# A change to a kernel

A Trainium2 kernel in raw Bass. Each change is traced through the code before it is run; then its result is given, and at the end why.

## The inputs

From the reference program:

~~~python
D_MODEL = 1024
BATCH = 1
SEQ = 512
DEPTH = 2
CHUNK = 64
HEAD_DIM = 64
NORM_EPS = 1e-6
D_FF = 2816
A_HEADS = 4
A_LEFT_CHUNKS = 8
A_REL_PAST = 128
A_REL_SIZE = CHUNK + A_REL_PAST
B_HEADS = 4
B_CONV = 4
C_Q_HEADS = 8
C_KV_HEADS = 2
C_WINDOW = 128
C_WINDOW_CHUNKS = C_WINDOW // CHUNK
ROPE_THETA = 10000.0
N_BRANCH = 3
N_ADA = 9
A_W = A_HEADS * HEAD_DIM
B_W = B_HEADS * HEAD_DIM
C_QW = C_Q_HEADS * HEAD_DIM
C_KVW = C_KV_HEADS * HEAD_DIM
IN_SIZES = (A_W, A_W, A_W, 3 * B_W, B_W, B_HEADS, B_HEADS, C_QW, C_KVW, C_KVW, N_BRANCH * D_MODEL)
IN_TOTAL = 3 * A_W + 4 * B_W + 2 * B_HEADS + C_QW + 2 * C_KVW + N_BRANCH * D_MODEL
F32 = jnp.float32
kernel_name = 'hybrid_chunk_causal_encoder_block'
_drawn_inputs = setup_inputs
def setup_inputs(seed: int = 0) -> dict:
    key = jax.random.key(seed)
    ks = jax.random.split(key, 24)
    def nrm(k, shape, scale):
        return jax.random.normal(k, shape, jnp.float32) * scale
    def gain(k, shape):
        return 1.0 + 0.05 * jax.random.normal(k, shape, jnp.float32)
    dt = jnp.exp(jax.random.uniform(ks[12], (DEPTH, B_HEADS), jnp.float32, math.log(1e-3), math.log(1e-1)))
    return {
        'x': nrm(ks[0], (BATCH, SEQ, D_MODEL), 1.0),
        'c': nrm(ks[1], (BATCH, D_MODEL), 1.0),
        'ada_w': nrm(ks[2], (DEPTH, D_MODEL, N_ADA * D_MODEL), 0.5 * D_MODEL ** -0.5),
        'ada_b': nrm(ks[3], (DEPTH, N_ADA * D_MODEL), 0.1),
        'ffn1_norm_g': gain(ks[4], (DEPTH, D_MODEL)),
        'ffn1_w_in': nrm(ks[5], (DEPTH, D_MODEL, 2 * D_FF), D_MODEL ** -0.5),
        'ffn1_w_out': nrm(ks[6], (DEPTH, D_FF, D_MODEL), D_FF ** -0.5),
        'mix_norm_g': gain(ks[7], (DEPTH, D_MODEL)),
        'mix_w_in': nrm(ks[8], (DEPTH, D_MODEL, IN_TOTAL), D_MODEL ** -0.5),
        'a_rel_bias': nrm(ks[9], (DEPTH, A_HEADS, A_REL_SIZE), 0.5),
        'b_conv_w': nrm(ks[10], (DEPTH, B_CONV, 3 * B_W), B_CONV ** -0.5),
        'b_a_log': jnp.log(jax.random.uniform(ks[11], (DEPTH, B_HEADS), jnp.float32, 1.0, 16.0)),
        'b_dt_bias': dt + jnp.log(-jnp.expm1(-dt)),
        'b_norm_g': gain(ks[13], (DEPTH, HEAD_DIM)),
        'c_sinks': nrm(ks[14], (DEPTH, C_Q_HEADS), 1.0),
        'w_up_a': nrm(ks[15], (DEPTH, A_W, D_MODEL), A_W ** -0.5),
        'w_up_b': nrm(ks[16], (DEPTH, B_W, D_MODEL), B_W ** -0.5),
        'w_up_c': nrm(ks[17], (DEPTH, C_QW, D_MODEL), C_QW ** -0.5),
        'mix_w_out': nrm(ks[18], (DEPTH, D_MODEL, D_MODEL), D_MODEL ** -0.5),
        'ffn2_norm_g': gain(ks[19], (DEPTH, D_MODEL)),
        'ffn2_w_in': nrm(ks[20], (DEPTH, D_MODEL, 2 * D_FF), D_MODEL ** -0.5),
        'ffn2_w_out': nrm(ks[21], (DEPTH, D_FF, D_MODEL), D_FF ** -0.5),
        'final_norm_g': gain(ks[22], (D_MODEL,)),
    }
def setup_inputs(seed=0):
    import zlib
    import numpy as np
    out = dict(_drawn_inputs(seed))
    spreads = {}
    factors = {'ffn1_norm_g': 5.019,
     'mix_norm_g': 3.318,
     'a_rel_bias': 3.478,
     'b_norm_g': 6.765,
     'c_sinks': 46.651,
     'ffn2_norm_g': 5.062}
    for name, (base, spread) in spreads.items():
        noise = np.random.default_rng([zlib.crc32(name.encode()), seed]).standard_normal(out[name].shape)
        drawn = base * np.exp(spread * noise) if base else spread * noise
        out[name] = jnp.asarray(drawn.astype(out[name].dtype))
    for name, factor in factors.items():
        out[name] = (out[name] * factor).astype(out[name].dtype)
    return out
~~~

## The kernel

This version passes the check below. Parts that the changes do not touch are left out, as marked.

~~~python
from contextlib import ExitStack
import numpy as np
import concourse.bass as bass
from concourse import mybir
F32 = mybir.dt.float32
F32R = mybir.dt.float32r
ALU = mybir.AluOpType
ACT = mybir.ActivationFunctionType
AX = mybir.AxisListType
P = 128
D_MODEL, SEQ, DEPTH = 1024, 512, 2
CHUNK, HEAD = 64, 64
D_FF = 2816
EPS = 1e-6
KD = D_MODEL // P
TT = SEQ // P
NCH = SEQ // CHUNK
F_HALF = (12, 10)
KMAX = max(F_HALF)
ADA_FIRST, ADA_LAYER, ADA_MAIN = 16, 72, 56
ADA_LOTS = KD
RAW = 4
UNITS = 180
# ... lines 24 to 40 left out
HALF = CHUNK // 2
# ... lines 42 to 46 left out
    def __init__(self, sem, per_layer, credit=0):
        self.sem, self.per_layer, self.credit = sem, per_layer, credit
    def at(self, layer, n):
        return layer * self.per_layer + (n + self.credit)
def encoder_kernel(nc, a, out):
    ctx = ExitStack()
    with ctx:
        base = [16512]
        def place(name, shape, dt, at=None):
# ... lines 56 to 69 left out
        wh = place("wh", [P, 2, KMAX * P], F32R)
        wl = place("wl", [P, 2, KMAX * P], F32R)
# ... lines 72 to 78 left out
        final_g = place("final_g", [P, KD], F32)
# ... lines 80 to 82 left out
        gate_eff = place("gate_eff", [P, KD], F32)
        ident = place("ident", [P, P], F32)
        ones_mean = place("ones_mean", [P, P], F32)
        eps = place("eps", [P, 3], F32)
# ... lines 87 to 107 left out
        root_tok = place("root_tok", [P, TT], F32)
        rstd_tok = place("rstd_tok", [P, TT], F32)
# ... lines 110 to 113 left out
        ssq = place("ssq", [P, SEQ], F32)
        sq = place("sq", [P, 2, SEQ], F32)
# ... lines 116 to 118 left out
        hh = place("hh", [P, KMAX, SEQ], F32R, A0)
        hl = place("hl", [P, KMAX, SEQ], F32R, A0 + KMAX * 2048)
# ... lines 121 to 154 left out
        PS = ctx.enter_context(nc.psum_tensor("PS", [P, 8, SEQ], F32))
# ... lines 156 to 159 left out
        def sig(name, per_layer=0, credit=0):
            return Signal(ctx.enter_context(nc.semaphore(name)), per_layer, credit)
        arrived = [sig(f"arrived{j}", 16 * UNITS // RAW) for j in range(RAW)]
        hi_ready = sig("hi_ready", UNITS, RAW)
        lo_ready = sig("lo_ready", UNITS, RAW)
        unit_done = sig("unit_done", UNITS, 2)
# ... lines 166 to 192 left out
        norm_mm = sig("norm_mm", 3)
        rstd_mm = sig("rstd_mm", 3)
        root_done = sig("root_done", 3)
        rstd_done = sig("rstd_done", 3)
# ... lines 197 to 202 left out
        hl_done = sig("hl_done", 44)
        x_done = sig("x_done", 40, 2)
        sq_done = sig("sq_done", 24)
        ssq_done = sig("ssq_done", 18)
# ... lines 207 to 277 left out
        o_lo = sig("o_lo", 8)
        sig_done = sig("sig_done", 8)
        merge_step = sig("merge_step", 16)
        up_part = sig("up_part", 16)
        mg_part = sig("mg_part", 8)
# ... lines 283 to 288 stand in the diff
        def half_columns(m, lv, which):
            return m[:, :, :].rearrange("p s (b two w) -> p (s b) two w", two=2, w=2 ** lv)[:, :, which, :]
        def half_bank(bank, lv):
            return PS[:, bank, 0:8 * HALF].rearrange("p (b w) -> p b w", w=2 ** lv)
        def norm_index(l, s):
# ... lines 294 to 299 stand in the diff
        def _(e):
            e.dma_start(ones_mean[:, :], a["ones_mean"]).then_inc(mean_in.sem, 16)
            e.dma_start(cond_k[:, :], a["c_k"]).then_inc(cond_k_in.sem, 16)
            for j in range(KD // 2):
                e.dma_start(x[:, 2 * j:2 * j + 2, :], a["x"][:, 2 * j:2 * j + 2, :]).then_inc(x_in[j].sem, 16)
            e.dma_start(ident_q[:, :], a["ident_q"]).then_inc(consts_in.sem, 16)
            for t, src in ((eps, "eps"), (ident, "ident"), (ada_b, "ada_b"), (final_g, "final_g")):
# ... lines 307 to 310 left out
            def load(l, m, j, src, K, norms=0):
                if norms and j < 2:
                    e.wait_ge(shift_mm.sem, norms)
                n = l * UNITS + (4 * m + j + 1)
                e.wait_ge(hi_ready.sem, n)
                e.wait_ge(lo_ready.sem, n)
                e.dma_start(raw[:, j, 0:K * P], src).then_inc(arrived[j].sem, 16)
            for l in range(DEPTH):
                def ffn(first, name):
                    m0 = first // RAW
                    for half, F in enumerate(F_HALF):
                        start = l == 0 and first == 0 and half == 0
                        if start:
                            for j in range(4):
                                if j < 2:
                                    ada_lot(j)
                                elif j == 2:
# ... lines 328 to 336 left out
                        norms = 0 if half or start else norm_index(l, first // SUB) + 1
                        with e.Fori(1 - half, F // 2) as i:
                            for j in range(4):
                                load(l, m0 + i, j, a[name + "_in"][l * 44 + F_HALF[0] * 2 * half + 4 * i + j], KD, norms)
                        m0 += F // 2
                        with e.Fori(0, 2) as i:
                            for j in range(4):
                                load(l, m0 + i, j, a[f"{name}_out{half}"][l * 8 + 4 * i + j], F)
                        m0 += 2
                ffn(0, "ffn1")
                e.wait_ge(x_done.sem, x_done.at(l, 0))
# ... lines 348 to 352 left out
                for j in range(4):
                    load(l, MIX // RAW, j, a["mix_in"][l * 44 + j], KD)
                with e.Fori(1, 11) as i:
                    for j in range(4):
                        load(l, MIX // RAW + i, j, a["mix_in"][l * 44 + 4 * i + j], KD, norm_index(l, 1) + 1)
                with e.Fori(0, 2) as i:
                    for j in range(4):
                        load(l, U_UP // RAW + i, j, a["mix_up"][l * 8 + 4 * i + j], KD)
                with e.Fori(0, 2) as i:
# ... lines 362 to 370 stand in the diff
        def _(e):
            e.wait_ge(arrived[3].sem, 16)
            for t, src in ((tri, "tri"), (same_chunk, "same_chunk"), (tri_c, "tri_c"), (later_c, "later_c"), (ident_c, "ident_c"),
                           (cos, "cos"),
                           (sin, "sin"), (c_mask, "c_mask"), (a_mask, "a_mask")):
# ... lines 376 to 380 left out
            def load_rotated(l, i):
# ... lines 382 to 386 left out
                for p0 in range(0, P, 32):
                    p1 = p0 + 32 if p0 % 64 == 0 else p0 - 32
                    e.dma_start(sq[p0:p0 + 32, i % 2, :], ct[i][p1:p1 + 32, :]).then_inc(rot_in[i % 2].sem, 16)
            def spread_rows(l):
                e.wait_ge(rows_done.sem, rows_done.at(l, 2))
                for c in range(2):
                    for dst, r in ((g_rows, slice(0, 4)), (b_rows, slice(32, 36))):
# ... lines 394 to 398 left out
                for c in range(2):
                    half = slice(64 * c, 64 * c + 64)
                    for dst, src, there in ((gb[half, :], g_rows[c:c + 1].rearrange("c t s j -> c (t s j)"), gb_in),
                                            (bb[half, :], b_rows[c:c + 1].rearrange("c t s j -> c (t s j)"), bb_in)):
                        e.dma_start(dst, src.broadcast_to([64, 16 * CHUNK])).then_inc(there.sem, 16)
# ... lines 404 to 420 left out
        def _(e):
            def unit(l, n, j, K, bank, xh, xl, waits=None, ks=None, used=False):
                ks = range(K) if ks is None else ks
                if ks[0] == 0:
                    e.wait_ge(lo_ready.sem, n + (1 + RAW))
                for k in ks:
                    if waits is not None:
                        waits(k)
                    for w, v in ((wh, xh), (wh, xl), (wl, xh)):
                        mm = e.matmul(PS[:, bank, :], w[:, j % 2, k * P:(k + 1) * P], v[:, k, :],
                                      start=(k == 0 and w is wh and v is xh), stop=(k == K - 1 and w is wl))
                    if used and k < K - 1:
                        mm.then_inc(row_used.sem, 1)
                if ks[-1] == K - 1:
                    mm.then_inc(unit_done.sem, 1)
# ... lines 436 to 444 left out
            def first_pair(l, n, banks, s):
                for step in range(KD + LAG):
                    if (l, s) == (0, 0) and 1 <= step < KD - 1:
                        first_sums(step + 1)
                    for j, k, terms in ((0, step, 0), (1, step - LAG, None), (0, step, 1)):
                        if not 0 <= k < KD:
                            continue
                        if k == 0:
                            e.wait_ge(lo_ready.sem, n + (j + 1 + RAW))
# ... lines 454 to 462 left out
                        if k == KD - 1 and terms != 0:
                            mm.then_inc(unit_done.sem, 1)
            def spread():
# ... lines 466 to 468 left out
                mm.then_inc(rstd_mm.sem, 1)
            def token_sums(v, first, last):
                for t in range(TT):
                    for g in range(4):
                        mm = e.matmul(PS[32 * g:32 * g + 32, 6, t:t + 1], v[:, t * P + 32 * g:t * P + 32 * g + 32],
                                      ones_mean[:, 0:1], start=first and t == 0, stop=last and t == TT - 1,
                                      skip_group_check=True)
                return mm
            def first_units(l, n, banks, s):
# ... lines 478 to 485 left out
                mm.then_inc(norm_mm.sem, 1)
                unit(l, n, 0, KD, banks[0], yh, yl, row_there, range(3, 5))
                e.wait_ge(rstd_done.sem, rstd_done.at(l, s + 1))
# ... lines 489 to 507 left out
            def norm(l, s):
                e.wait_ge(ssq_done.sem, ssq_done.at(l, 6 * (s + 1)))
                token_sums(ssq[:, :], True, False)
                e.wait_ge(sq_done.sem, sq_done.at(l, 8 * (s + 1)))
                mm = token_sums(sq[:, 1, :], False, True)
                mm.then_inc(norm_mm.sem, 1)
                if (l, s) == (0, 0):
                    e.wait_ge(cond_done.sem, 1)
                    first_sums(0)
                e.wait_ge(rstd_done.sem, rstd_done.at(l, s + 1))
                spread()
                if (l, s) == (0, 0):
                    first_sums(1)
            def ffn(l, s, first):
                base_f = 22 * (s // 2)
                n0 = first
                for half, F in enumerate(F_HALF):
                    def in_unit(i, j):
                        n = l * UNITS + 4 * i + (n0 + j)
                        f = l * 44 + 2 * i + (base_f + F_HALF[0] * half + j // 2)
                        e.wait_ge((h_done if j % 2 else silu_done).sem, f + 1)
                        unit(l, n, j, KD, (0, 2, 1, 3)[j], uh, ul)
                    if half == 0:
                        e.wait_ge(h_done.sem, h_done.at(l, base_f - 1))
                        if (l, s) == (0, 0):
                            first_pair(l, l * UNITS + n0, (0, 2), s)
                            in_unit(0, 2)
                        else:
                            first_units(l, l * UNITS + n0, (0, 2), s)
                            e.wait_ge(silu_done.sem, silu_done.at(l, base_f))
                            third_unit(l, l * UNITS + n0, s, 1)
                        in_unit(0, 3)
                    with e.Fori(1 - half, F // 2) as i:
                        for j in range(4):
# ... lines 542 to 556 stand in the diff
                    unit(l, l * UNITS + (MIX + m), m, KD, m % 4, uh, ul)
                at_quarter = [0]
                def gates(quarters):
                    for _ in range(quarters):
                        g, part = divmod(at_quarter[0], 4)
                        at_quarter[0] += 1
                        m = gate_unit(g)
                        if part == 0:
                            if g == 18:
                                e.wait_ge(exp_done.sem, exp_done.at(l, TT - 1))
                            elif g == 23:
# ... lines 568 to 570 left out
                        unit(l, l * UNITS + (MIX + m), m, KD, gate_bank(g), uh, ul,
                             ks=range(2 * part, 2 * part + 2))
                def proj_a(i, ks=range(KD)):
                    if ks[0] == 0:
                        e.wait_ge(in_done.sem, in_done.at(l, M_A + i))
                    unit(l, l * UNITS + (MIX + M_A + i), M_A + i, KD, 7, uh, ul, ks=ks)
                e.wait_ge(in_done.sem, l * 44 + 2)
                first_units(l, l * UNITS + MIX, (0, 1), 1)
                e.wait_ge(in_done.sem, in_done.at(l, -1))
                third_unit(l, l * UNITS + MIX, 1, 2)
# ... lines 581 to 691 left out
                def state_to_outputs(n):
                    for s in HALVES_IN_TURN:
# ... lines 694 to 696 left out
                        e.matmul(PS[r, 6 + n % 2, o0:o0 + CHUNK], st[r, n, pair, :],
                                 bp[r, pair, n * CHUNK:(n + 1) * CHUNK], start=n < 2 and pair == 0, stop=False,
                                 skip_group_check=True)
# ... lines 700 to 883 left out
                for d in range(KD):
                    n = l * UNITS + (U_UP + d)
                    e.wait_ge(mg_used.sem, l * 8 + (d + 1))
                    e.wait_ge(lo_ready.sem, n + (1 + RAW))
                    for b, ks in ((2, range(4, 8)), (1, range(2, 4)), (0, range(0, 2))):
# ... lines 889 to 891 left out
                        for k in ks:
                            for w, v in ((wh, oh), (wh, ol), (wl, oh)):
                                mm = e.matmul(PS[:, 3 * (d % 2) + b, :], w[:, d % 2, k * P:(k + 1) * P], v[:, k, :],
                                              start=(k == ks[0] and w is wh and v is oh),
                                              stop=(k == ks[-1] and w is wl))
                        mm.then_inc((up_part if b else unit_done).sem, 1)
                def m_there(k):
                    e.wait_ge(ml_done.sem, ml_done.at(l, k + 1))
                def out_unit(d):
                    e.wait_ge(x_done.sem, x_done.at(l, out_index(l, 1, 0, d) - 1))
                    n = l * UNITS + U_OUT + d
                    if d != 1:
                        unit(l, n, d, KD, 6 + d % 2, uh, ul, m_there if d == 0 else None)
                        return
                    e.wait_ge(hi_ready.sem, n + (1 + RAW))
                    for k in range(KD):
                        for v in (uh, ul):
                            e.matmul(PS[:, 7, :], wh[:, 1, k * P:(k + 1) * P], v[:, k, :], start=k == 0 and v is uh,
                                     stop=False)
                    e.wait_ge(lo_ready.sem, n + (1 + RAW))
                    for k in range(KD):
                        mm = e.matmul(PS[:, 7, :], wl[:, 1, k * P:(k + 1) * P], uh[:, k, :], start=False, stop=k == KD - 1)
                    mm.then_inc(unit_done.sem, 1)
                for d in range(KD):
                    out_unit(d)
            e.wait_ge(mean_in.sem, 16)
            for _ in range(WAKE):
                e.matmul(PS[:, 3, 0:P], ones_mean[:, :], ones_mean[:, :], start=True, stop=True)
            e.wait_ge(consts_in.sem, 16 * 6)
            norm(0, 0)
            for l in range(DEPTH):
# ... lines 923 to 929 stand in the diff
                for j in range(4):
                    if last and to_norm and j == 3:
                        pass
                    elif j < 2:
                        split(l, m0, i, j + 2, K)
                    elif not last:
                        split(l, m0 + 1, i, j - 2, K)
                    elif nxt is not None:
                        split(l, m0 + 1, i, j - 2, nxt)
                    use(i, j)
            peeled = 1 if deferred is not None or bodies == 2 else 0
            if deferred is not None:
# ... lines 942 to 948 left out
            elif peeled:
                body(0, False)
            if bodies > 2:
                with e.Fori(peeled, bodies - 1) as i:
# ... lines 953 to 955 left out
        def _(e):
            def split(l, m0, i, j, K):
                e.wait_ge(arrived[j].sem, l * (16 * UNITS // RAW) + 16 * i + 16 * (m0 + 1))
                e.wait_ge(unit_done.sem, l * UNITS + 4 * i + (4 * m0 + j + 1))
                e.activation(wh[:, j % 2, 0:K * P], raw[:, j, 0:K * P], ACT.Copy).then_inc(hi_ready.sem, 1)
            def multiplied(l, n, i=0):
                e.wait_ge(unit_done.sem, l * UNITS + 4 * i + (n + 3))
            def square(l, s, d):
                if d >= 3:
                    e.wait_ge(ssq_done.sem, ssq_done.at(l, 6 * (s + 1) + d - 2))
                e.activation(ssq[:, :] if d == 0 else sq[:, d % 2, :], x[:, d, :], ACT.Square).then_inc(sq_done.sem, 1)
            def scaled(l, s, d):
                if d == 0:
                    e.wait_ge(mods_done.sem, mods_done.at(l, s + 1))
                e.activation(scaled_rows(s)[0][:, d, :], x[:, d, :], ACT.Identity, scale=scale_eff[:, d:d + 1],
                             bias=eps[:, 2:3]).then_inc(yh_done.sem, 1)
            def root(l, s):
                e.wait_ge(norm_mm.sem, norm_mm.at(l, s + 1))
                e.activation(root_tok[:, :], PS[:, 6, 0:TT], ACT.Sqrt, bias=eps[:, 0:1]).then_inc(root_done.sem, 1)
            def norm(l, s, n):
                q = norm_index(l, s)
                split(l, n // 4, 0, 1, KD)
                root(l, s)
                e.wait_ge(rstd_mm.sem, rstd_mm.at(l, s + 1))
                e.activation(h32[:, 1, :], PS[:, 6, :], ACT.Copy).then_inc(rstd_kept.sem, 1)
                split(l, n // 4, 0, 2, KD)
                for k in range(KD):
                    if k < KD - 1:
                        e.wait_ge(row_used.sem, (KD - 1) * q + k + 1)
                    else:
                        multiplied(l, n + 1)
                    e.wait_ge(t_done.sem, t_done.at(l, 8 * s + k + 1))
                    e.activation(uh[:, k, :], t_buf[:, k % 4, :], ACT.Identity, bias=mod[:, k:k + 1])\
                        .then_inc(uh_done.sem, 1)
                split(l, n // 4, 0, 3, KD)
            def ffn(l, s, first, last):
                base_f = 22 * (s // 2)
                for half, F in enumerate(F_HALF):
                    f0 = base_f + F_HALF[0] * half
                    def use_in(i, j):
                        multiplied(l, first + j, i)
                        f = l * 44 + 2 * i + (f0 + j // 2)
                        if apart and isinstance(i, int) and (i, j) == (0, 0):
                            e.wait_ge(scaled_out.sem, 2 * norm_index(l, s) + 1)
                            e.wait_ge(shift_done.sem, 2 * norm_index(l, s) + 2)
                            e.activation(silu_s[:, 0, :], silu_s[:, 0, :], ACT.Silu, bias=shift_out[:, 0:1])\
                                .then_inc(silu_done.sem, 1)
                        elif j % 2 == 0:
                            e.wait_ge(h_done.sem, f + 1)
                            e.activation(silu_s[:, j // 2, :], PS[:, j // 2, :], ACT.Silu).then_inc(silu_done.sem, 1)
                        else:
                            e.wait_ge(h_done.sem, f + 3)
                            dst = hh[:, bass.ds(2 * i + j // 2, 1), :].rearrange("p a n -> p (a n)")
                            e.activation(dst, h32[:, j // 2, :], ACT.Copy).then_inc(hh_done.sem, 1)
                    apart = half == 0 and (l, s) != (0, 0)
# ... lines 1011 to 1017 stand in the diff
                            e.wait_ge(x_done.sem, x_done.at(l, out_index(l, s, half, d) + 1))
                            square(l, s, d)
                            if not last_norm:
                                scaled(*next_norm, d)
                    next_norm = (l, 1) if s == 0 else (l + 1, 0)
                    last_norm = next_norm[0] == DEPTH
# ... lines 1024 to 1029 stand in the diff
                    split(l, (n + 2) // 4, 0, (n + 2) % 4, KD)
                def project(m, dst, bank):
                    if m < 2:
                        e.wait_ge(scaled_out.sem, 2 * norm_index(l, 1) + m + 1)
                        e.wait_ge(shift_done.sem, 2 * norm_index(l, 1) + 2)
                        e.activation(dst, dst, ACT.Identity, bias=shift_out[:, m:m + 1]).then_inc(in_done.sem, 1)
                        return
                    ahead(MIX + m)
                    multiplied(l, MIX + m)
                    e.activation(dst, PS[:, bank, :], ACT.Silu if m in (6, 7) else ACT.Copy).then_inc(in_done.sem, 1)
                def projected_a(i):
                    multiplied(l, MIX + M_A + i)
# ... lines 1042 to 1045 left out
                def gate_step(g):
# ... lines 1047 to 1049 left out
                    multiplied(l, MIX + m)
                    if g >= 2:
                        e.wait_ge(gate_out[g % 2].sem, gate_out[g % 2].at(l, 16 * (g // 2)))
                    hold = (gate_hold, ssq)[g % 2]
# ... lines 1054 to 1058 left out
                def ab_nonlinear():
# ... lines 1060 to 1065 left out
                    e.activation(sc[:, 112:128], sc[:, 96:112], ACT.Ln, bias=eps[:, 1:2]).then_inc(ab_a.sem, 1)
# ... lines 1067 to 1075 left out
                for m in range(14):
# ... lines 1077 to 1083 left out
                    if 8 <= m <= 11:
# ... lines 1085 to 1088 left out
                        e.activation(sq[:, i % 2, :], bp[:, i, :], ACT.Square).then_inc(l2_sq.sem, 1)
# ... lines 1090 to 1135 left out
                for i in range(2):
                    e.activation(sq[:, i, :], bp[:, 4 + i, :], ACT.Square).then_inc(on_sq.sem, 1)
# ... lines 1138 to 1153 left out
                for t in range(TT):
# ... lines 1155 to 1158 left out
                    for h in range(8):
                        score = PS[:, 2 * (t % 2) + h // 4, (h % 4) * P:(h % 4 + 1) * P] if t else sco[:, h, cols]
                        e.activation(sco[:, h, cols], score, ACT.Exp, scale=HEAD ** -0.5 if t else 1.0,
                                     bias=mx[:, 16 + h:17 + h], accum_out=mx[:, 32 + h:33 + h])
# ... lines 1163 to 1232 left out
                for d in range(KD):
# ... lines 1234 to 1237 left out
                    e.wait_ge(x_done.sem, x_done.at(l, out_index(l, 1, 0, d) + 1))
                    square(l, 1, d)
                    scaled(l, 2, d)
            e.sem_inc(hi_ready.sem, RAW)
# ... lines 1242 to 1247 left out
            e.activation(warm[:, 0:1], eps[:, 0:1], ACT.Sqrt)
            root(0, 0)
            def first_row(k):
# ... lines 1251 to 1254 left out
                e.activation(uh[:, k, :], xn[k][:, :], ACT.Identity, scale=scale_eff[:, k:k + 1], bias=mod[:, k:k + 1])\
                    .then_inc(uh_done.sem, 1)
                e.activation(first_t[k % 4], xn[k][:, :], ACT.Identity, scale=scale_eff[:, k:k + 1],
                             bias=mod[:, k:k + 1]).then_inc(t_done.sem, 1)
# ... lines 1259 to 1268 left out
            for l in range(DEPTH):
                if l:
                    norm(l, 0, 0)
                ffn(l, 0, 0, False)
                norm(l, 1, SUB)
# ... lines 1274 to 1280 stand in the diff
            def split(l, m0, i, j, K):
                e.wait_ge(hi_ready.sem, l * UNITS + 4 * i + (4 * m0 + j + 1 + RAW))
                TTo(wl[:, j % 2, 0:K * P], raw[:, j, 0:K * P], wh[:, j % 2, 0:K * P], ALU.subtract)\
                    .then_inc(lo_ready.sem, 1)
            def multiplied(l, n, i=0):
                e.wait_ge(unit_done.sem, l * UNITS + 4 * i + (n + 3))
            def add_square(l, s, d, every=False):
                if d == 0 or (d == KD - 1 and not every):
                    return
                e.wait_ge(sq_done.sem, sq_done.at(l, 8 * (s + 1) + d + 1))
                if d >= 2:
                    e.wait_ge(ssq_done.sem, ssq_done.at(l, 6 * (s + 1) + d - 1))
                TTo(ssq[:, :], ssq[:, :], sq[:, d % 2, :], ALU.add)\
                    .then_inc((ssq_done if d < KD - 1 else ssq_all).sem, 1)
            def scaled_lo(l, s, d):
                e.wait_ge(yh_done.sem, 8 * norm_index(l, s) + d + 1)
                yh, yl = scaled_rows(s)
                STT(out=yl[:, d, :], in0=x[:, d, :], scalar=scale_eff[:, d:d + 1], in1=yh[:, d, :],
                    op0=ALU.mult, op1=ALU.subtract).then_inc(yl_done.sem, 1)
            def inverse_root(l, s):
                e.wait_ge(root_done.sem, root_done.at(l, s + 1))
                e.reciprocal(rstd_tok[:, :], root_tok[:, :]).then_inc(rstd_done.sem, 1)
            def shift_and_scale(l, s):
                e.wait_ge(ada_step.sem, ada_step.at(l, (0, 32, 56)[s]))
                q, v = bass.ds(l * 3 + s, 1), bass.ds(l * 72 + 24 * s, 16)
                TTo(mod[:, :], ada_sum[:, v], ada_b[:, v], ALU.add).then_inc(mod_done.sem, 1)
# ... lines 1307 to 1311 left out
            def norm(l, s, n):
                q = norm_index(l, s)
                scaled_lo(l, s, KD - 1)
                inverse_root(l, s)
                split(l, n // 4, 0, 1, KD)
                e.wait_ge(rstd_kept.sem, q + 1)
                def scaled(k):
                    if k >= 4:
                        e.wait_ge(ul_done.sem, ul_done.at(l, 8 * s + k - 3))
                    STT(out=t_buf[:, k % 4, :], in0=x[:, k, :], scalar=scale_eff[:, k:k + 1], in1=h32[:, 1, :],
                        op0=ALU.mult, op1=ALU.mult).then_inc(t_done.sem, 1)
                for k in range(4):
                    scaled(k)
                split(l, n // 4, 0, 2, KD)
                for k in range(KD):
                    e.wait_ge(uh_done.sem, uh_done.at(l, 8 * s + k + 1))
                    STT(out=ul[:, k, :], in0=t_buf[:, k % 4, :], scalar=mod[:, k:k + 1], in1=uh[:, k, :],
                        op0=ALU.add, op1=ALU.subtract).then_inc(ul_done.sem, 1)
                    if k + 4 < KD:
                        scaled(k + 4)
                split(l, n // 4, 0, 3, KD)
                e.wait_ge(shift_mm.sem, q + 1)
                for j in range(2):
                    c = slice(j * HALF, (j + 1) * HALF)
                    STT(out=pick[:, c], in0=PS[:, 7, c], scalar=1.0, in1=ident_q[:, :], op0=ALU.mult, op1=ALU.mult,
                        accum_out=shift_out[:, j:j + 1]).then_inc(shift_done.sem, 1)
            def times_root(l, n, banks, dsts):
                for j in range(2):
                    multiplied(l, n + j)
                    TTo(dsts[j], h32[:, 1, :], PS[:, banks[j], :], ALU.mult).then_inc(scaled_out.sem, 1)
            def ada_unit(l, pair, j, u):
                e.wait_ge(ada_in[j].sem, l * (16 * ADA_LAYER // 2) + 16 * pair + 16)
                STT(out=ada_raw[:, j, :], in0=ada_raw[:, j, :], scalar=1.0, in1=cond[:, :], op0=ALU.mult, op1=ALU.mult,
# ... lines 1345 to 1349 left out
            def gate_mods(l, s):
                e.wait_ge(ada_step.sem, ada_step.at(l, (8, 32, 56)[s]))
                v = bass.ds(l * 72 + (24 * s + 16), KD)
                TTo(gate_sum[:, :], ada_sum[:, v], ada_b[:, v], ALU.add).then_inc(gate_sum_done.sem, 1)
                e.wait_ge(gate_sum_done.sem, gate_sum_done.at(l, s + 1))
                TS(gate_eff[:, :], gate_sum[:, :], 1.0 if s == 1 else 0.5, None, ALU.mult)\
                    .then_inc(gate_mods_done.sem, 1)
                e.wait_ge(gate_mods_done.sem, gate_mods_done.at(l, s + 1))
# ... lines 1358 to 1363 stand in the diff
                    f0 = base_f + F_HALF[0] * half
                    def use_in(i, j):
                        if j % 2 == 0:
                            return
                        f = l * 44 + 2 * i + (f0 + j // 2)
                        multiplied(l, first + j, i)
                        e.wait_ge(silu_done.sem, f + 3)
                        if apart and isinstance(i, int) and (i, j) == (0, 1):
                            e.wait_ge(scaled_out.sem, 2 * norm_index(l, s) + 2)
                            e.wait_ge(shift_done.sem, 2 * norm_index(l, s) + 2)
                            STT(out=h32[:, 0, :], in0=h32[:, 0, :], scalar=shift_out[:, 1:2], in1=silu_s[:, 0, :],
                                op0=ALU.add, op1=ALU.mult).then_inc(h_done.sem, 1)
# ... lines 1376 to 1380 left out
                        TTo(hl[:, slot, :].rearrange("p a n -> p (a n)"), h32[:, j // 2, :],
                            hh[:, slot, :].rearrange("p a n -> p (a n)"), ALU.subtract).then_inc(hl_done.sem, 1)
                        if s == 0:
                            for b in range(2):
                                ada_main(l, 2 * i + (j // 2 + 16 * half), b)
                        elif half == 0:
                            ada_next(l, i + ADA_MAIN // 2, j // 2)
                    apart = half == 0 and (l, s) != (0, 0)
                    n = first
                    steps(e, l, first, 2 * F, KD, F, split, use_in, False,
                          (lambda: times_root(l, n, (0, 2), (silu_s[:, 0, :], h32[:, 0, :]))) if apart else None)
                    first += 2 * F
                    if half == 0:
                        gate_mods(l, s)
                    next_norm = (l, 1) if s == 0 else (l + 1, 0)
                    to_norm = half == 1 and next_norm[0] < DEPTH
# ... lines 1397 to 1402 stand in the diff
                            scaled_lo(*next_norm, 4 * i + j - 1)
                        if half == 1:
                            add_square(l, s, 4 * i + j, to_norm)
                        if s == 0 and (half == 0 or i == 0):
                            ada_main(l, 2 * i + (j // 2 + 12 + 14 * half), j % 2)
                        elif s == 2 and half == 0 and j % 2:
                            ada_next(l, i + (ADA_MAIN // 2 + 6), j // 2)
                    steps(e, l, first, 8, F, None if half == 1 and not to_norm else KD, split, use_out, to_norm)
                    first += 8
            def mixing(l):
                def ahead(n):
                    split(l, (n + 2) // 4, 0, (n + 2) % 4, KD)
                def ab_decay():
                    e.wait_ge(ab_a.sem, ab_a.at(l, 4))
                    STT(out=sc[:, 192:208], in0=sc[:, 64:80], scalar=0.0, in1=sc[:, 112:128], op0=ALU.max, op1=ALU.add)\
                        .then_inc(ab_v.sem, 1)
                    e.wait_ge(ab_v.sem, ab_v.at(l, 3))
                    STT(out=by_t(0), in0=by_t(192), scalar=-1.0,
                        in1=sc[:, 224:228].unsqueeze(1).broadcast_to([P, TT, 4]), op0=ALU.mult, op1=ALU.mult)\
# ... lines 1422 to 1425 left out
                by_s = lambda m: m.unsqueeze(1).broadcast_to([P, 8, CHUNK])
                pair_of = lambda m, q: m[:, 512 * q:512 * q + 512].rearrange("p (s n) -> p s n", s=8)
                def differences(q):
                    e.wait_ge(gb_in.sem, gb_in.at(l, 32))
                    TTo(lT[q][:, :, :], pair_of(gb, q), sc[:, 128 + 8 * q:136 + 8 * q].unsqueeze(2)
                        .broadcast_to([P, 8, CHUNK]), ALU.subtract).then_inc(diff_step.sem, 1)
                    e.wait_ge(diff_step.sem, diff_step.at(l, q + 1))
                    TTo(lT[q][:, :, :], lT[q][:, :, :], by_s(later_c[:, :]), ALU.add).then_inc(diff_done.sem, 1)
# ... lines 1434 to 1438 left out
                for m in range(14):
# ... lines 1440 to 1446 left out
                    if m >= 10:
                        i = m - 10
                        e.wait_ge(l2_root.sem, l2_root.at(l, i + 1))
                        e.reciprocal(h32[:, i % 2, :], h32[:, i % 2, :]).then_inc(l2_inv.sem, 1)
# ... lines 1451 to 1471 left out
                    if m == 6:
                        TTo(a_bias[:, :, :], a_bias[:, :, :], a_mask[:, :].unsqueeze(1).broadcast_to([P, 4, 2 * P]),
                            ALU.add).then_inc(bias_masked.sem, 1)
# ... lines 1475 to 1477 left out
                    if m == 7:
# ... lines 1479 to 1481 left out
                        TTo(by_t(64), sc[:, 32:64].rearrange("p (t s) -> p t s", t=TT)[:, :, 0:4],
                            small[:, 0:4].unsqueeze(1).broadcast_to([P, TT, 4]), ALU.add).then_inc(ab_v.sem, 1)
# ... lines 1484 to 1522 left out
                def rope(i):
                    e.wait_ge(rot_in[i % 2].sem, rot_in[i % 2].at(l, 64 * (i // 2 + 1)))
                    TTo(sq[:, i % 2, :], sq[:, i % 2, :], sin[:, :], ALU.mult).then_inc(rot_step.sem, 1)
                    TTo(ct[i][:, :], ct[i][:, :], cos[:, :], ALU.mult).then_inc(rot_step.sem, 1)
                    e.wait_ge(rot_step.sem, rot_step.at(l, 2 * i + 2))
                    TTo(ct[i][:, :], ct[i][:, :], sq[:, i % 2, :], ALU.add).then_inc(rope_done.sem, 1)
# ... lines 1529 to 1547 left out
                for q in range(PAIRS):
# ... lines 1549 to 1570 left out
                    for lv in range(LEVELS):
# ... lines 1572 to 1586 left out
                        if lv >= 1:
                            e.wait_ge(z_mm.sem, z_mm.at(l, 5 * q + lv))
                            if lv < LEVELS - 1:
                                first = half_columns(Tm, lv, 0)
                                TTo(first, first, half_bank(7, lv), ALU.subtract).then_inc(tm_done.sem, 1)
# ... lines 1592 to 1620 left out
                def normalised(i):
                    e.wait_ge(on_root.sem, on_root.at(l, i + 1))
                    e.reciprocal(h32[:, i, :], h32[:, i, :]).then_inc(on_step.sem, 1)
# ... lines 1624 to 1632 left out
                def score_maxima_c(t):
                    e.wait_ge(s_mm.sem, s_mm.at(l, t + 1))
                    scores = PS[:, 2 * (t % 2):2 * (t % 2) + 2, :].rearrange("p b (c n) -> p (b c) n", c=4)
                    if t == 0:
                        STT(out=sco[:, :, 0:P], in0=scores, scalar=HEAD ** -0.5,
                            in1=c_mask[:, :].unsqueeze(1).broadcast_to([P, 8, P]),
                            op0=ALU.mult, op1=ALU.add).then_inc(bias_done.sem, 1)
# ... lines 1640 to 1648 left out
                def probs_c(t):
                    cols = slice((t % 2) * P, (t % 2 + 1) * P)
                    e.wait_ge(exp_done.sem, exp_done.at(l, t + 1))
                    TTo(mx[:, 48:56], mx[:, 32:40], mx[:, 40:48], ALU.add).then_inc(s_step.sem, 1)
                    e.wait_ge(s_step.sem, s_step.at(l, 5 * t + 4))
                    e.reciprocal(mx[:, 56:64], mx[:, 48:56]).then_inc(s_step.sem, 1)
# ... lines 1655 to 1681 left out
                def scaled_scores_a(t):
# ... lines 1683 to 1688 left out
                    STT(out=sA[:, :, near:w], in0=PS[:, 0:4, near:w], scalar=HEAD ** -0.5,
                        in1=a_bias[:, :, 256 - (w - near):256], op0=ALU.mult, op1=ALU.add).then_inc(bias_done.sem, 1)
# ... lines 1691 to 1694 left out
                def probs_a(t):
                    w = (t + 1) * P
                    e.wait_ge(exp_done.sem, exp_done.at(l, 4 + t + 1))
                    e.reciprocal(mx[:, 56:60], mx[:, 32:36]).then_inc(s_step.sem, 1)
# ... lines 1699 to 1717 left out
                for d in range(KD):
# ... lines 1719 to 1727 left out
                    TTo(up_m[:, 1, :], up_m[:, 1, :], up_m[:, 2, :], ALU.add).then_inc(merge_step.sem, 1)
# ... lines 1729 to 1734 left out
                    TTo(up_m[:, 3 + d % 2, :], up_m[:, 0, :], up_m[:, 1, :], ALU.add).then_inc(merge_step.sem, 1)
# ... lines 1736 to 1760 left out
            def first_sums(k):
# ... lines 1762 to 1768 left out
                TTo(mod[:, k:k + 1], ada_sum[:, k:k + 1], ada_b[:, k:k + 1], ALU.add).then_inc(first_mods.sem, 1)
                STT(out=scale_eff[:, k:k + 1], in0=ada_sum[:, KD + k:KD + k + 1], scalar=norm_g[:, 0, k:k + 1],
                    in1=scale_0[:, k:k + 1], op0=ALU.mult, op1=ALU.add).then_inc(first_mods.sem, 1)
# ... lines 1772 to 1779 left out
            e.wait_ge(rstd_mm.sem, 1)
# ... lines 1781 to 1793 left out
            for l in range(DEPTH):
                if l:
                    norm(l, 0, 0)
                ffn(l, 0, 0, False)
                norm(l, 1, SUB)
# ... lines 1799 to 1809 stand in the diff
    return np.ascontiguousarray(w.transpose(0, 3, 2, 1, 4)).reshape(-1, P, K // P * P)
def _cols(v):
    v = v.reshape(v.shape[:-1] + (v.shape[-1] // P, P))
    return np.ascontiguousarray(np.moveaxis(v, -1, 0))
def _layout(i):
    f32 = np.float32
    L = DEPTH
    i = {k: np.asarray(v) for k, v in i.items()}
    o = {}
    o["x"] = _cols(i["x"].reshape(SEQ, D_MODEL)).transpose(0, 2, 1)
    o["c"] = i["c"].reshape(1, D_MODEL)
    first = i["ada_w"][0, :, 0:2 * D_MODEL].reshape(KD, P, 2, KD, 4, HALF)
    o["ada_first"] = np.ascontiguousarray(first.transpose(3, 1, 0, 4, 2, 5)).reshape(KD, P, KD, 4, CHUNK)
# ... lines 1823 to 1827 left out
    o["final_g"] = _cols(i["final_norm_g"])
    F = D_FF // P
    pairs = np.stack([np.arange(D_FF).reshape(F, P), D_FF + np.arange(D_FF).reshape(F, P)], 1).reshape(-1)
# ... lines 1831 to 1892 left out
~~~

## The check

Each version is built for the chip and then run in the instruction-level simulator with its race detector on. The run must end, and the outputs must be finite and agree with the reference within bounds. A version can fail by a data race, a semaphore race, a deadlock, NaN or inf, wrong values, a read of memory that it has not written, or a refusal by the build. The simulator fills memory that was never written with NaN and refuses most reads of bytes that still belong to an earlier tile.

## Change 1, to the kernel above

~~~diff
--- before.py
+++ after.py
@@ -283,6 +283,10 @@
         mg_used = sig("mg_used", 8, 2)
         mh_done = sig("mh_done", 8)
         ml_done = sig("ml_done", 8)
+        half_mm = sig("half_mm")
+        x_half = sig("x_half")
+        sq_half = sig("sq_half")
+        ssq_half = sig("ssq_half")
         out_ready = sig("out_ready")
         out_done = [sig(f"out_done{j}") for j in range(2)]
         block = ctx.enter_context(nc.Block())
@@ -294,6 +298,10 @@
             return 3 * l + s - 1
         def scaled_rows(s):
             return (hh, hl) if s == 2 else (uh, ul)
+        def tokens_of(h):
+            return slice(h * SEQ // 2, (h + 1) * SEQ // 2)
+        def ends_here(l, s, half):
+            return (l, s, half) == (DEPTH - 1, 2, 1)
         def out_index(l, sub, half, d):
             return (0, 16, 24)[sub] + (8 * half if sub != 1 else 0) + d
         @block.sync
@@ -362,9 +370,11 @@
                     for j in range(4):
                         load(l, U_OUT // RAW + i, j, a["mix_out"][l * 8 + 4 * i + j], KD)
                 ffn(2 * SUB, "ffn2")
-            for d in range(KD):
-                e.wait_ge(out_ready.sem, d + 1)
-                e.dma_start(out[:, d, :], x[:, d, :]).then_inc(out_done[d % 2].sem, 16)
+            for h in range(2):
+                for d in range(0, KD, 2):
+                    e.wait_ge(out_ready.sem, KD * h + d + 2)
+                    e.dma_start(out[:, d:d + 2, tokens_of(h)], x[:, d:d + 2, tokens_of(h)])\
+                        .then_inc(out_done[d // 2 % 2].sem, 16)
             for j in range(2):
                 e.wait_ge(out_done[j].sem, 16 * KD // 2)
         @block.gpsimd
@@ -542,15 +552,61 @@
                             in_unit(i, j)
                     n0 += 2 * F
                     fs = base_f + (F_HALF[0] if half == 0 else 22)
-                    with e.Fori(0, 2) as i:
+                    def out_unit(i, j):
+                        n = l * UNITS + 4 * i + (n0 + j)
+                        e.wait_ge(x_done.sem, l * 40 + 4 * i + (out_index(l, s, half, j) + 1))
+                        def h_there(k):
+                            if k >= F - 2:
+                                e.wait_ge(hl_done.sem, hl_done.at(l, fs - (F - 1 - k)))
+                        unit(l, n, j, F, 4 + j % 2, hh, hl, h_there if j == 0 else None)
+                    if ends_here(l, s, half):
                         for j in range(4):
-                            n = l * UNITS + 4 * i + (n0 + j)
-                            e.wait_ge(x_done.sem, l * 40 + 4 * i + (out_index(l, s, half, j) + 1))
-                            def h_there(k):
-                                if k >= F - 2:
-                                    e.wait_ge(hl_done.sem, hl_done.at(l, fs - (F - 1 - k)))
-                            unit(l, n, j, F, 4 + j % 2, hh, hl, h_there if j == 0 else None)
+                            out_unit(0, j)
+                        for j in range(2):
+                            out_unit(1, j)
+                        last_units(l, n0, F)
+                    else:
+                        with e.Fori(0, 2) as i:
+                            for j in range(4):
+                                out_unit(i, j)
                     n0 += 8
+            def half_sums(h):
+                for i, v in enumerate((ssq[:, :], sq[:, 1, :])):
+                    for t in (2 * h, 2 * h + 1):
+                        for g in range(4):
+                            mm = e.matmul(PS[32 * g:32 * g + 32, 6 + h, t:t + 1], v[:, t * P + 32 * g:t * P + 32 * g + 32],
+                                          ones_mean[:, 0:1], start=i == 0 and t == 2 * h, stop=i == 1 and t == 2 * h + 1,
+                                          skip_group_check=True)
+                mm.then_inc(norm_mm.sem, 1)
+            def half_spread(h):
+                e.wait_ge(rstd_done.sem, rstd_done.at(DEPTH, h + 1))
+                for t in (2 * h, 2 * h + 1):
+                    mm = e.matmul(PS[:, 6 + h, t * P:(t + 1) * P], rstd_tok[:, t:t + 1].broadcast_to([P, P]), ident[:, :],
+                                  start=True, stop=True)
+                mm.then_inc(rstd_mm.sem, 1)
+            def last_units(l, n0, F):
+                for h in range(2):
+                    for j in range(2, 4):
+                        n = l * UNITS + 4 + n0 + j
+                        if h == 0:
+                            e.wait_ge(lo_ready.sem, n + (1 + RAW))
+                            e.wait_ge(x_done.sem, l * 40 + 4 + (out_index(l, 2, 1, j) + 1))
+                        for k in range(F):
+                            if (h, j, k) == (1, 2, 3):
+                                e.wait_ge(ssq_half.sem, 1)
+                                e.wait_ge(sq_half.sem, 2)
+                                half_sums(0)
+                            if (h, j, k) == (1, 2, 7):
+                                half_spread(0)
+                            for w, v in ((wh, hh), (wh, hl), (wl, hh)):
+                                mm = e.matmul(PS[:, (0 if h else 4) + j % 2, tokens_of(h)], w[:, j % 2, k * P:(k + 1) * P],
+                                              v[:, k, tokens_of(h)], start=(k == 0 and w is wh and v is hh),
+                                              stop=(k == F - 1 and w is wl))
+                        mm.then_inc((unit_done if h else half_mm).sem, 1)
+                e.wait_ge(ssq_done.sem, ssq_done.at(l, 24))
+                e.wait_ge(sq_done.sem, sq_done.at(l, 32))
+                half_sums(1)
+                half_spread(1)
             def mixing(l):
                 def proj(m):
                     e.wait_ge(in_done.sem, l * 44 + (m + 1))
@@ -923,7 +979,6 @@
                 ffn(l, 0, 0)
                 mixing(l)
                 ffn(l, 2, 2 * SUB)
-            norm(DEPTH, 0)
         def steps(e, l, first, count, K, nxt, split, use, to_norm=False, deferred=None):
             bodies, m0 = count // 4, first // 4
             def body(i, last):
@@ -1011,7 +1066,10 @@
                     steps(e, l, first, 2 * F, KD, F, split, use_in, False, (lambda: None) if apart else None)
                     first += 2 * F
                     def use_out(i, j):
-                        if half == 1:
+                        if ends_here(l, s, half) and 4 * i + j >= KD - 2:
+                            if j == 3:
+                                last_squares(l)
+                        elif half == 1:
                             d = 4 * i + j
                             if d == 1:
                                 e.activation(warm[:, 0:1], eps[:, 0:1], ACT.Sqrt)
@@ -1024,6 +1082,21 @@
                     steps(e, l, first, 8, F, None if half == 1 and last_norm else KD, split, use_out,
                           half == 1 and not last_norm)
                     first += 8
+            def half_root(h):
+                e.wait_ge(norm_mm.sem, norm_mm.at(DEPTH, h + 1))
+                e.activation(root_tok[:, 2 * h:2 * h + 2], PS[:, 6 + h, 2 * h:2 * h + 2], ACT.Sqrt, bias=eps[:, 0:1])\
+                    .then_inc(root_done.sem, 1)
+            def last_squares(l):
+                for h in range(2):
+                    for d in (KD - 2, KD - 1):
+                        if h == 0:
+                            e.wait_ge(ssq_done.sem, ssq_done.at(l, 18 + d - 2))
+                            e.wait_ge(x_half.sem, d - (KD - 3))
+                        else:
+                            e.wait_ge(x_done.sem, x_done.at(l, out_index(l, 2, 1, d) + 1))
+                        e.activation(sq[:, d % 2, tokens_of(h)], x[:, d, tokens_of(h)], ACT.Square)\
+                            .then_inc((sq_done if h else sq_half).sem, 1)
+                    half_root(h)
             def mixing(l):
                 e.wait_ge(layer_in.sem, layer_in.at(l, 80))
                 def ahead(n):
@@ -1274,7 +1347,6 @@
                 mixing(l)
                 norm(l, 2, 2 * SUB)
                 ffn(l, 2, 2 * SUB, True)
-            root(DEPTH, 0)
         @block.vector
         def _(e):
             TTo, TS, STT = e.tensor_tensor, e.tensor_scalar, e.scalar_tensor_tensor
@@ -1358,6 +1430,42 @@
             def residual(l, s, half, d, bank):
                 STT(out=x[:, d, :], in0=PS[:, bank, :], scalar=gate_eff[:, d:d + 1], in1=x[:, d, :],
                     op0=ALU.mult, op1=ALU.add).then_inc(x_done.sem, 1)
+            def half_inverse(h):
+                e.wait_ge(root_done.sem, root_done.at(DEPTH, h + 1))
+                e.reciprocal(rstd_tok[:, 2 * h:2 * h + 2], root_tok[:, 2 * h:2 * h + 2]).then_inc(rstd_done.sem, 1)
+            def final_rows(h, rows):
+                c = tokens_of(h)
+                for d in rows:
+                    STT(out=x[:, d, c], in0=x[:, d, c], scalar=final_g[:, d:d + 1], in1=PS[:, 6 + h, c],
+                        op0=ALU.mult, op1=ALU.mult).then_inc(out_ready.sem, 1)
+            def last_rows(l, first):
+                def residual_half(h, d):
+                    c = tokens_of(h)
+                    STT(out=x[:, d, c], in0=PS[:, (0 if h else 4) + d % 2, c], scalar=gate_eff[:, d:d + 1], in1=x[:, d, c],
+                        op0=ALU.mult, op1=ALU.add).then_inc((x_done if h else x_half).sem, 1)
+                def add_square_half(h):
+                    c = tokens_of(h)
+                    TTo(ssq[:, c], ssq[:, c], sq[:, 0, c], ALU.add).then_inc((ssq_done if h else ssq_half).sem, 1)
+                e.wait_ge(half_mm.sem, 1)
+                residual_half(0, KD - 2)
+                e.wait_ge(sq_half.sem, 1)
+                e.wait_ge(ssq_done.sem, ssq_done.at(l, 23))
+                add_square_half(0)
+                e.wait_ge(half_mm.sem, 2)
+                residual_half(0, KD - 1)
+                half_inverse(0)
+                e.wait_ge(rstd_mm.sem, rstd_mm.at(DEPTH, 1))
+                final_rows(0, range(0, 3))
+                multiplied(l, first + 2)
+                residual_half(1, KD - 2)
+                final_rows(0, range(3, KD))
+                e.wait_ge(sq_done.sem, sq_done.at(l, 31))
+                add_square_half(1)
+                multiplied(l, first + 3)
+                residual_half(1, KD - 1)
+                half_inverse(1)
+                e.wait_ge(rstd_mm.sem, rstd_mm.at(DEPTH, 2))
+                final_rows(1, range(KD))
             def ffn(l, s, first, last):
                 base_f = 22 * (s // 2)
                 for half, F in enumerate(F_HALF):
@@ -1397,6 +1505,10 @@
                     if to_norm:
                         shift_and_scale(*next_norm)
                     def use_out(i, j):
+                        if ends_here(l, s, half) and 4 * i + j >= KD - 2:
+                            if j == 3:
+                                last_rows(l, first + 4)
+                            return
                         multiplied(l, first + j, i)
                         residual(l, s, half, 4 * i + j, 4 + j % 2)
                         if to_norm and 4 * i + j:
@@ -1799,11 +1911,6 @@
                 mixing(l)
                 norm(l, 2, 2 * SUB)
                 ffn(l, 2, 2 * SUB, True)
-            inverse_root(DEPTH, 0)
-            e.wait_ge(rstd_mm.sem, 3 * DEPTH + 1)
-            for d in range(KD):
-                STT(out=x[:, d, :], in0=x[:, d, :], scalar=final_g[:, d:d + 1], in1=PS[:, 6, :],
-                    op0=ALU.mult, op1=ALU.mult).then_inc(out_ready.sem, 1)
 def _units(w, cols):
     L, K, _ = w.shape
     w = w[:, :, cols].reshape(L, K // P, P, len(cols) // P, P)
~~~

### Trace

1. Hunks in order.
- Four new semaphores: `half_mm`, `x_half`, `sq_half`, `ssq_half`.
- Helpers `tokens_of` (columns 0:256 and 256:512) and `ends_here` (l=1, s=2, half=1).
- Sync: eight output DMAs of two rows by half the tokens, on `out_ready` and `out_done`.
- PE: `out_unit` factored out; `last_units` does d=6,7 by halves (banks 4,5, then 0,1); `half_sums`/`half_spread` use banks 6,7.
- PE: `norm(DEPTH, 0)` removed.
- ACT: `use_out` sends d=6,7 to `last_squares`; `half_root` added; `root(DEPTH, 0)` removed.
- DVE: `half_inverse`, `final_rows`, `last_rows` added; `use_out` returns early; old tail removed.

2. Are the unit numbers right? For out units, `steps` has count 8, so 2 bodies with `body(0, False)` peeled; `i` is an int there, as the old test `d == 1` also needs. The last body splits j=2,3 at its j=0,1, and `nxt` is None at j=2,3, so nothing overwrites `wh`/`wl` slots 0 and 1 while both halves use them. `n = l * UNITS + 4 + n0 + j` with a wait of `n + (1 + RAW)` equals `unit`'s wait at i=1. `n0` is still unadvanced. Weights are safe for the second pass.

3. Is bank 4 free for d=6 half 0? The wait is l*40 + 4 + (24+8+2+1) = l*40+39. With credit 2 this is 37 residuals of the layer, indices 0..36, and index 36 is d=4, bank 4's last reader. For j=3 it is 40, so d=5 and bank 5. Both match.

4. Are banks 0 and 1 free for half 1? Their earlier readers are the SiLU reads of `PS[:, j // 2, :]`. `h_there` at k=F-1 waits `hl_done.at(l, 44)`; each `hl` needs `h32`, hence the SiLU. PE is past that in `out_unit(0, 0)`. No reader is left.

5. PE to DVE on half 0: `half_mm` is 1 after d=6, 2 after d=7. DVE reads bank 4 while PE is on 5, and bank 5 while PE is on bank 0. The PSUM rule concerns bank and quadrant; these banks differ.

6. Squares by count. ACT h=0, d=6 waits ssq_done 18+4=22 (add of d=4, the last reader of `sq[:, 0]`); d=7 waits 23 (d=5's add, reader of slot 1). `x_half` thresholds are d-5, i.e. 1 and 2. DVE: `half_mm`≥1, residual, `sq_half`≥1, ssq_done 23, add to `ssq[:, 0:256]`, then `half_mm`≥2, residual for d=7. ACT's second square needs `x_half` 2, which follows ACT's first square. No circle here. Each of these semaphores is raised by one engine's in-order queue and is never cleared.

7. PE at (h=1, j=2, k=3) waits `ssq_half` 1 and `sq_half` 2; both depend only on PE's half 0, already issued. `half_sums(0)` reads tokens 0:256 of `ssq` (d=0..6) and `sq[:, 1]` (d=7): the sum is complete. Start flags: i=0, t=0 starts in each of four quadrants and clears bank 6's bits, as the Trainium skill's PSUM page says; t=1 then overwrites its clear column, and i=1 adds. For h=1, t=2 starts in bank 7 likewise. Bank 0's open accumulation is another bank and keeps its bits.

8. Chain for half 0: norm_mm 7 = at(DEPTH,1), given three per layer; ACT `half_root(0)` reads bank 6 columns 0:2; root_done 7; DVE reciprocal into columns 0:2; rstd_done 7; PE at k=7 spreads columns 0:256 of bank 6. The spread waits on the reciprocal, which waits on the root, so ACT's read of bank 6 is over. rstd_mm 7 then releases `final_rows(0, range(0, 3))`. Columns 0:256 are all written.

9. Could the earlier tenants of banks 6 and 7 still be read? Bank 6's copy into `h32[:, 1, :]` raises `rstd_kept`, on which DVE waits before its ffn. Bank 7's pick reads raise `shift_done`, on which DVE waits before the first h. Both precede the `hl_done` that PE has observed.

10. Half 1 on DVE: `multiplied(l, first + 2)` receives first+4, so unit first+6, threshold n+3: the unit itself plus credit 2. PE raises `unit_done` only at h=1, so once per unit. `residual_half(1, 6)` raises x_done to l*40+41, which equals ACT's wait at(l, 39). ACT raises sq_done to 31; DVE waits 31, adds, ssq_done 24. `residual_half(1, 7)` gives at(l, 40), sq_done 32. PE's final waits 24 and 32 are the counts that the removed norm had: at(1,24)=18+24=42=at(2,6), and 56 in both.

11. Could DVE stall PE by `final_rows(0, range(3, KD))` in front of sq_done 31? Those rows need nothing new, and PE by then needs only the final sums. `half_inverse(1)` waits root 8, from norm_mm 8, after `half_sums(1)`: PE needs ssq_done 24 and sq_done 32, and both need from DVE only instructions ahead of that wait. The order is acyclic.

12. Is x safe? `final_rows(0, ...)` overwrites columns 0:256 after rstd_mm 7, which follows both `sq_half` increments, so ACT's reads are over, d=0..5 included by sq_done 30 earlier. `final_rows(1, ...)` follows rstd_mm 8, hence sq_done 32. DVE's read of its own `residual_half` result goes round through ACT and PE first, so it does not rest on queue order. Writes to `sq`, `ssq`, `root_tok`, `rstd_tok` for half 1 are in columns disjoint from half 0's readers.

13. Output. Waits are 8h+d+2: 2,4,6,8, then 10..16; increments come in rows 0..7 for each half, so both rows are ready. `out_done[d // 2 % 2]` gets 4 DMAs each, 64 = `16 * KD // 2`, awaited only as a total. A half-0 DMA may be in flight while DVE writes half 1 of the same rows; the bytes are disjoint: row 0 is columns 0:256 against 256:512.

14. Operands: each STT has one PSUM input; each matmul writes at most 256 columns of one bank; transposing by `ident` is covered by `consts_in`. The semaphore total includes omitted declarations and cannot be formed; four more is small growth. `ends_here`, `last_rows`, `last_squares`, `last_units` are defined before their calls.

15. Weighing: no fault has been found. The riskiest new access is the half-0 output DMA beside DVE's half-1 writes to x, closed by the disjoint `tokens_of` columns; next is bank 0 reuse, closed by `hl_done`. The forecast is that the version passes.

Verdict before the run: it passes the check (chance of passing: 88 in 100).

### Result

The version passed the check. It also gave the right result on a Trainium2 chip.

## Why change 1 passed

A near version failed with a data race:

~~~text
PsumBankConflict: PSUM bank conflict (core 0): PE WRITE(PS) and the earlier DVE READ(PS) both use PSUM bank 4, partitions 0-31, and nothing orders them: the earlier instruction is DVE instruction #1596 and engine PE is only synchronized with DVE instructions through #1594.
[cut]
~~~

From that version to this one:

~~~diff
--- before.py
+++ after.py
@@ -600,10 +600,10 @@
                                 half_spread(0)
                             for w, v in ((wh, hh), (wh, hl), (wl, hh)):
-                                mm = e.matmul(PS[:, 4 + j % 2, tokens_of(h)], w[:, j % 2, k * P:(k + 1) * P],
+                                mm = e.matmul(PS[:, (0 if h else 4) + j % 2, tokens_of(h)], w[:, j % 2, k * P:(k + 1) * P],
                                               v[:, k, tokens_of(h)], start=(k == 0 and w is wh and v is hh),
                                               stop=(k == F - 1 and w is wl))
                         mm.then_inc((unit_done if h else half_mm).sem, 1)
-                e.wait_ge(ssq_done.sem, ssq_done.at(l, 18))
-                e.wait_ge(sq_done.sem, sq_done.at(l, 24))
+                e.wait_ge(ssq_done.sem, ssq_done.at(l, 24))
+                e.wait_ge(sq_done.sem, sq_done.at(l, 32))
                 half_sums(1)
                 half_spread(1)
@@ -1091,5 +1091,5 @@
                     for d in (KD - 2, KD - 1):
                         if h == 0:
-                            e.wait_ge(ssq_done.sem, ssq_done.at(l, 12 + d - 2))
+                            e.wait_ge(ssq_done.sem, ssq_done.at(l, 18 + d - 2))
                             e.wait_ge(x_half.sem, d - (KD - 3))
                         else:
@@ -1442,5 +1442,5 @@
                 def residual_half(h, d):
                     c = tokens_of(h)
-                    STT(out=x[:, d, c], in0=PS[:, 4 + d % 2, c], scalar=gate_eff[:, d:d + 1], in1=x[:, d, c],
+                    STT(out=x[:, d, c], in0=PS[:, (0 if h else 4) + d % 2, c], scalar=gate_eff[:, d:d + 1], in1=x[:, d, c],
                         op0=ALU.mult, op1=ALU.add).then_inc((x_done if h else x_half).sem, 1)
                 def add_square_half(h):
@@ -1450,5 +1450,5 @@
                 residual_half(0, KD - 2)
                 e.wait_ge(sq_half.sem, 1)
-                e.wait_ge(ssq_done.sem, ssq_done.at(l, 17))
+                e.wait_ge(ssq_done.sem, ssq_done.at(l, 23))
                 add_square_half(0)
                 e.wait_ge(half_mm.sem, 2)
@@ -1460,5 +1460,5 @@
                 residual_half(1, KD - 2)
                 final_rows(0, range(3, KD))
-                e.wait_ge(sq_done.sem, sq_done.at(l, 23))
+                e.wait_ge(sq_done.sem, sq_done.at(l, 31))
                 add_square_half(1)
                 multiplied(l, first + 3)
~~~

The tightest place is the start of half 1 on PE. The `lo_ready` and `x_done` waits in `last_units` stand under `if h == 0`, so PE issues the first matmuls of half 1 of d=6, k=0 to 2, without waiting for DVE's half-0 read; the `ssq_half` wait comes only at k=3. DVE may still be reading half 0 in `residual_half(0, KD - 2)`, which takes bank 4 after `half_mm` reaches 1.

In the near version half 1 wrote `PS[:, 4 + j % 2, tokens_of(h)]`, again bank 4. Its columns were 256:512 against 0:256, but the PSUM page of the Trainium skill says two engines collide per bank and 32-partition quadrant, disjoint columns included. The message gives the same rule: PE write against DVE read, bank 4, partitions 0-31, unordered. DVE #1596 is likely `residual_half(0, KD - 2)`; the message does not name the line.

Here `(0 if h else 4)` picks the bank pair in both the matmul (`+ j % 2`) and the residual (`+ d % 2`), so half 1 uses banks 0 and 1. Their SiLU readers are finished: `h_there` waits for `hl_done.at(l, 44)` in `out_unit(0, 0)`.

The near version also waited for `ssq_done.at(l, 18)` and `sq_done.at(l, 24)`, counts reached before this group. Here they are 24 and 32, and the other three changed counts rise by 6 or 8 in the same way. What the low counts alone do was not run.

The trace in hindsight. The forecast was right. Steps 3 to 5 decided it: bank 4 belongs to half 0 of d=6, bank 0 to half 1, and `hl_done` at 44 frees banks 0 and 1. Step 10 recounts `ssq_done` 24 and `sq_done` 32 correctly; for l=1 they are 42 and 56. Step 4's link from `hl` to the SiLU rests partly on left-out vector lines, though `e.wait_ge(silu_done.sem, f + 3)` is printed. Step 14 left the semaphore total open; the build settles it.

To carry over. When a matmul group is split into column halves so that one engine can read the first half while TensorE computes the second, check that the second half goes to another PSUM bank or waits for that read, since disjoint columns of one bank still collide.
